# A change to a kernel

A Trainium2 kernel in Tile. Each change is traced through the code before it is run; then its result is given, and at the end why.

## The inputs

From the reference program:

~~~python
D_MODEL = 2048
BATCH = 1
SEQ = 256
DEPTH = 4
N_MIXERS = 4
N_SSD = (DEPTH + 3) // 4
N_FOX = (DEPTH + 2) // 4
N_MLA = (DEPTH + 1) // 4
N_S5 = DEPTH // 4
ALPHA = (2.0 * DEPTH) ** 0.25
BETA = (8.0 * DEPTH) ** -0.25
LN_EPS = 1e-5
RMS_EPS = 1e-6
Q_BLOCK = 128
SSD_EXPAND = 2
SSD_D_INNER = SSD_EXPAND * D_MODEL
SSD_HEADDIM = 64
SSD_HEADS = SSD_D_INNER // SSD_HEADDIM
SSD_GROUPS = 8
SSD_STATE = 128
SSD_CONV = 4
SSD_CHUNK = 128
SSD_CONV_DIM = SSD_D_INNER + 2 * SSD_GROUPS * SSD_STATE
SSD_IN_DIM = SSD_D_INNER + SSD_CONV_DIM + SSD_HEADS
DT_PROJ_SCALE = 0.1
FOX_HEADS = 16
FOX_HEAD_DIM = D_MODEL // FOX_HEADS
FOX_WIDTH = FOX_HEADS * FOX_HEAD_DIM
FOX_IN_DIM = 4 * FOX_WIDTH + FOX_HEADS
FGATE_PROJ_SCALE = 0.1
MLA_HEADS = 16
MLA_Q_RANK = 512
MLA_KV_RANK = 512
MLA_NOPE = 128
MLA_ROPE = 64
MLA_V = 128
MLA_WIDTH = MLA_HEADS * MLA_V
MLA_IN_DIM = MLA_Q_RANK + MLA_KV_RANK + MLA_ROPE + MLA_WIDTH
ROPE_BASE = 10000.0
S5_WIDTH = D_MODEL
S5_GROUP = 16
~~~

The reference program's inputs, by name, type and shape:

~~~text
x: float32 [1, 256, 2048]
positions: int32 [1, 256]
ln_g: float32 [4, 2048]
ln_b: float32 [4, 2048]
ssd_w_in: float32 [1, 2048, 10304]
ssd_conv_w: float32 [1, 4, 6144]
ssd_conv_b: float32 [1, 6144]
ssd_dt_bias: float32 [1, 64]
ssd_a_log: float32 [1, 64]
ssd_d: float32 [1, 64]
ssd_norm_w: float32 [1, 4096]
ssd_w_out: float32 [1, 4096, 2048]
fox_w_in: float32 [1, 2048, 8208]
fox_f_bias: float32 [1, 16]
fox_w_out: float32 [1, 2048, 2048]
mla_w_in: float32 [1, 2048, 3136]
mla_q_norm: float32 [1, 512]
mla_kv_norm: float32 [1, 512]
mla_w_q_up: float32 [1, 512, 3072]
mla_w_kv_up: float32 [1, 512, 4096]
mla_w_out: float32 [1, 2048, 2048]
s5_w_in: float32 [1, 2048, 4096]
s5_lambda_re: float32 [1, 128, 64]
s5_lambda_im: float32 [1, 128, 64]
s5_log_step: float32 [1, 128]
s5_b_re: float32 [1, 128, 64, 16]
s5_b_im: float32 [1, 128, 64, 16]
s5_c_re: float32 [1, 128, 16, 64]
s5_c_im: float32 [1, 128, 16, 64]
s5_d: float32 [1, 2048]
s5_w_glu: float32 [1, 2048, 2048]
s5_b_glu: float32 [1, 2048]
s5_w_out: float32 [1, 2048, 2048]
~~~

## The kernel

This version passes the check below. Parts that the changes do not touch are left out, as marked.

~~~python
import math
from contextlib import ExitStack
import numpy as np
import concourse.bass as bass
import concourse.tile as tile
from concourse import mybir
from concourse.masks import make_identity
F32 = mybir.dt.float32
F32R = mybir.dt.float32r
I32 = mybir.dt.int32
AF = mybir.ActivationFunctionType
ALU = mybir.AluOpType
AX = mybir.AxisListType
PSUM = bass.MemoryType.PSUM
P = 128
T = 256
D = 2048
KB = D // P
# ... lines 19 to 21 left out
BIG = 3.0e38
RSQRT_SEED = float(0x5F3759DF)
class Core:
    def __init__(self, tc, ctx, A):
        self.tc, self.nc, self.A = tc, tc.nc, A
        nc = self.nc
        pool = lambda name, bufs=1, **kw: ctx.enter_context(tc.tile_pool(name=name, bufs=bufs, **kw))
        self.cp = pool("consts")
        self.wp = pool("weights")
        self.hp = pool("hT")
        self.tp = pool("temps", 2)
        self.ps = pool("ps", 4, space=PSUM)
        self.dp = pool("dram", 1, space=bass.MemoryType.DRAM)
# ... lines 35 to 49 stand in the diff
        cm, st = (-1, 1) if keep_upper else (1, -1)
        self.nc.gpsimd.affine_select(m, m, [[0, blocks], [st, P]], ALU.is_ge, fill, base=0, channel_multiplier=cm)
        return m
    def block(self, src, n=2048):
        nc = self.nc
        out = []
        for i in range(2):
            r = self.wp.tile([P, n // 2], F32, tag="raw", bufs=7, name="raw")
            nc.sync.dma_start(r, src[:, i * (n // 2):(i + 1) * (n // 2)])
# ... lines 59 to 65 stand in the diff
        mm = self.nc.tensor.matmul
        mm(ps, s[0], m[0], start=first, stop=False)
        mm(ps, s[0], m[1], start=False, stop=False)
        mm(ps, s[1], m[0], start=False, stop=last)
    def acc(self, name="acc"):
# ... lines 71 to 81 stand in the diff
        for q, src in enumerate(srcs):
            halves = self.block(src, 4 * n)
            steps = [(i, j, t) for i in range(2) for j in range(2) for t in range(2)]
            if tail and q == len(srcs) - 1:
                steps.sort(key=lambda s: s[2])
            for i, j, t in steps:
                kb = 4 * q + 2 * i + j
                a = [x[kb0 + kb][:, t * P:(t + 1) * P] for x in aT]
# ... lines 90 to 96 stand in the diff
        for q, src in enumerate(srcs):
# ... lines 98 to 104 stand in the diff
                        end = kb == 4 * n - 1 and c % 2 == 1
# ... lines 106 to 111 stand in the diff
        seed = self.tp.tile([P, n], I32, tag=tag + "s", name="seed")
        nc.vector.tensor_scalar(seed, v.bitcast(I32), -0.5, RSQRT_SEED, op0=ALU.mult, op1=ALU.add)
        cur = seed.bitcast(F32)
# ... lines 115 to 127 left out
        nc.scalar.activation(e, a, AF.Exp, scale=-1.0)
# ... lines 129 to 142 left out
    def new_yT(self, pool, n=KB):
        yh = [pool.tile([P, T], F32R, name=f"yh{k}") for k in range(n)]
        yl = [pool.tile([P, T], F32R, name=f"yl{k}") for k in range(n)]
        return yh, yl
    def first_hT(self):
        nc, A = self.nc, self.A
        hT = self.new_hT()
        for q in range(4):
            raw = self.wp.tile([P, 4, T], F32, tag="raw", bufs=7, name="xraw")
# ... lines 152 to 156 left out
    def split(self, hi, lo, f):
        self.nc.scalar.copy(hi, f)
        self.nc.vector.tensor_tensor(lo, f, hi, op=ALU.subtract)
    def out_layer(self, li, parts, out=None):
        nc = self.nc
        hres = self.hres
        st = self.tp.tile([P, 2, 4, 6], F32, tag="bnst", name="bnst")
        for cb in range(4):
            ps = parts(cb)
# ... lines 166 to 180 left out
        hT = None if out is not None else self.new_hT()
        for c in range(4):
            cs = slice(c * 512, (c + 1) * 512)
# ... lines 184 to 186 left out
            if hT is not None:
                for half in range(2):
# ... lines 189 to 193 left out
                    for j in range(2):
                        kb = c * 4 + half * 2 + j
                        src = pt[:, j * T:(j + 1) * T]
                        g, b = self.gT[:, li, kb:kb + 1], self.bT[:, li, kb:kb + 1]
                        nc.scalar.activation(hT[0][kb], src, AF.Identity, bias=b, scale=g)
                        f = self.tp.tile([P, T], F32, tag="hf", name="hf")
                        nc.vector.tensor_scalar(f, src, g, b, op0=ALU.mult, op1=ALU.add)
# ... lines 201 to 211 stand in the diff
                eng.tensor_tensor(x, x, gb[0], op=ALU.mult)
                eng.tensor_tensor(x, x, gb[1], op=ALU.add)
                if out is not None:
                    nc.sync.dma_start(out[t * P:(t + 1) * P, cs], x)
        return hT
    def attend(self, lg, V, h, shift=None):
# ... lines 218 to 244 left out
def ssd(C, hT, out):
    nc, A = C.nc, C.A
    mm, tr = nc.tensor.matmul, nc.tensor.transpose
    G, E, NH = 8, 8, 64
    with C.tc.tile_pool(name="ssd", bufs=1) as sp, C.tc.tile_pool(name="ssd_t", bufs=1) as tp:
        arena = C.cp.tile([P, 4096], F32, tag="hres", name="arena")
        small = {}
        for k, shape in (("cw", [P, 48, 4]), ("cb", [P, 48]), ("nw", [P, 32]), ("dtb", [NH, 1]), ("alog", [NH, 1])):
# ... lines 253 to 273 left out
        def conv(src, ti, pool_tag, bufs):
            ps = C.acc("cps")
# ... lines 276 to 284 left out
        def decays():
# ... lines 286 to 295 left out
            for c in range(2):
                cs = slice(c * P, (c + 1) * P)
# ... lines 298 to 304 left out
        for g in range(G):
            zs = arena[:, 2048 + (g % 2) * 1024:2048 + (g % 2 + 1) * 1024].rearrange("p (t f) -> p t f", t=2)
            for t, ps in enumerate(C.proj_tok([A["ssd_z"][g, q] for q in range(4)], hT)):
                nc.scalar.activation(zs[:, t], ps, AF.Tanh, scale=0.5)
                nc.vector.scalar_tensor_tensor(zs[:, t], zs[:, t], 1.0, ps, op0=ALU.add, op1=ALU.mult)
# ... lines 310 to 316 stand in the diff
                nc.gpsimd.partition_broadcast(arena[:, r * 512:(r + 1) * 512], rows[32 * r:32 * r + 1])
            for c in range(2):
                for e in range(E):
# ... lines 320 to 325 left out
            for c in range(2):
                cs = slice(c * P, (c + 1) * P)
# ... lines 328 to 338 left out
            xs = tp.tile([P, 2, 512], F32, tag="xs", name="xs")
# ... lines 340 to 348 left out
            st = tp.tile([P, 512], F32, tag="st", name="st")
# ... lines 350 to 368 left out
            for half in range(2):
                pt = C.aux("ypt")
                for j in range(2):
                    for c in range(2):
                        k0 = (2 * half + j) * P
                        tr(pt[:, j * T + c * P:j * T + (c + 1) * P], xs[:, c, k0:k0 + P], C.ident)
                for j in range(2):
                    kb = 4 * g + 2 * half + j
# ... lines 377 to 383 stand in the diff
    H = 16
    with C.tc.tile_pool(name="fox", bufs=1) as fp, C.tc.tile_pool(name="fox_t", bufs=2) as tp, C.tc.tile_pool(name="s5p", bufs=1) as pp:
        C.lt = tp
        V = [fp.tile([P, 2, 512], F32, tag=f"V{g}", name=f"V{g}") for g in range(4)]
        def v_strip(cb):
            ps = C.proj_tok([A["fox_v"][cb, q] for q in range(4)], hT)
            for t in range(2):
                nc.scalar.copy(V[cb][:, t], ps[t])
        v_strip(0)
        fb = fp.tile([H, 1], F32, name="fb")
# ... lines 394 to 413 left out
        for h in range(H):
# ... lines 415 to 421 left out
            for nm in ("fox_q", "fox_k"):
                ps = C.acc(nm)
# ... lines 424 to 428 left out
            zps = C.acc("zps")
            C.proj_T(A["fox_z"][h], hT, zps[:, 0:T])
            th = tp.tile([P, T], F32, tag="th", name="th")
            nc.scalar.activation(th, zps[:, 0:T], AF.Tanh, scale=0.5)
            nc.vector.scalar_tensor_tensor(th, th, 1.0, zps[:, 0:T], op0=ALU.add, op1=ALU.mult)
            ck = tp.tile([P, 2, P], F32, tag="ck", name="ck")
            row = tp.tile([1, T], F32, tag="row", name="row")
            nc.gpsimd.dma_start(row, cum[h:h + 1, :])
            nc.gpsimd.partition_broadcast(ck.rearrange("p a b -> p (a b)"), row)
            ckm = tp.tile([P, 2, P], F32, tag="ckm", name="ckm")
            nc.gpsimd.tensor_tensor(ckm, ck, C.mask_lo, op=ALU.add)
            lps = C.aux("lps")
            mm = nc.tensor.matmul
            mm(lps[:, 0:128], q[:, 0:128], k[:, 0:128], start=True, stop=True)
            mm(lps[:, 128:256], q[:, 128:256], k[:, 128:256], start=True, stop=True)
            mm(lps[:, 256:384], q[:, 128:256], k[:, 0:128], start=True, stop=True)
            lg = tp.tile([P, 384], F32, tag="lg", name="lg")
            sc = P ** -0.5
# ... lines 447 to 449 left out
            y = tp.tile([P, T], F32, tag="yf", name="yf")
# ... lines 451 to 466 left out
def mla(C, hT, out):
    nc, A = C.nc, C.A
    H, R, NR = 16, 64, 512
    mm = nc.tensor.matmul
    with C.tc.tile_pool(name="mla", bufs=1) as mp, C.tc.tile_pool(name="mla_t", bufs=2) as tp:
        C.lt = tp
        pos_i = mp.tile([P, 2], I32, name="pos_i")
        nc.gpsimd.dma_start(pos_i, A["pos"])
        frq = mp.tile([P, 32], F32, name="frq")
        nc.gpsimd.dma_start(frq, A["inv_freq"])
        qn = mp.tile([P, 2, 4], F32, name="qn")
        nc.gpsimd.dma_start(qn, A["mla_nT"])
        pos = mp.tile([P, 2], F32, name="pos")
# ... lines 480 to 507 left out
        c0 = 0
        for si, n in enumerate(LAT_STRIPS):
            ps = C.proj_tok([A[f"mla_lat{si}"][q] for q in range(4)], hT, n=n)
# ... lines 511 to 549 left out
        zs = [mp.tile([P, T], F32, name=f"zs{h}") for h in range(H)]
        for h in range(H):
            zps = C.acc("zps")
            C.proj_T(A["mla_z"][h], hT, zps[:, 0:T])
            th = tp.tile([P, T], F32, tag="th", name="th")
# ... lines 555 to 557 left out
        for s in range(2):
            ps = C.proj_tok([A["mla_qr"][s, 0]], latT[0])
# ... lines 560 to 567 left out
        sc = (P + R) ** -0.5
        for g in range(4):
            qs, ks = [], []
# ... lines 571 to 578 left out
            for c in range(4):
# ... lines 580 to 583 left out
                lps = C.aux("lps")
                for d, qt, kt in ((0, 0, 0), (1, 1, 1), (2, 1, 0)):
                    o, a, e = lps[:, d * P:(d + 1) * P], slice(qt * P, (qt + 1) * P), slice(kt * P, (kt + 1) * P)
                    mm(o, q[:, a], k[:, e], start=True, stop=False)
                    mm(o, qr[:, a], kr_[:, e], start=False, stop=True)
                lg = tp.tile([P, 384], F32, tag="lg", name="lg")
                nc.vector.scalar_tensor_tensor(lg[:, 0:256], lps[:, 0:256], sc, C.mask_lo.rearrange("p a b -> p (a b)"), op0=ALU.mult, op1=ALU.subtract)
                nc.vector.tensor_scalar(lg[:, 256:384], lps[:, 256:384], sc, None, op0=ALU.mult)
                o = C.attend(lg, V, c)
                y = tp.tile([P, T], F32, tag="yf", name="yf")
                nc.vector.scalar_tensor_tensor(y, o[:, 0:T], 0.5, zs[h], op0=ALU.mult, op1=ALU.mult)
                C.split(yT[0][h], yT[1][h], y)
        return C.out_layer(2, lambda cb: C.proj_tok([A["mla_o"][cb, q] for q in range(4)], yT, tail=cb == 3), out)
LN2_HI = 0.693359375
LN2_LO = math.log(2.0) - LN2_HI
def s5_params(C, sp):
    nc, A = C.nc, C.A
# ... lines 601 to 612 stand in the diff
    s2k, ki = ki, ki.bitcast(I32)
    def expm1(x):
        V.tensor_scalar(x, x, -88.1, 88.8, op0=ALU.max, op1=ALU.min)
        V.tensor_scalar(k, x, 1.0 / math.log(2.0), ROUND, op0=M, op1=Ad)
        V.tensor_scalar(k, k, ROUND, None, op0=Sb)
# ... lines 618 to 625 left out
    V.scalar_tensor_tensor(step, pm, 1.0, s2k, op0=Ad, op1=M)
    V.tensor_tensor(ar, lre, step, op=M)
    V.tensor_tensor(ai, lim, step, op=M)
    expm1(ar)
    V.tensor_tensor(e1, pm, s2k, op=M)
    V.tensor_tensor(er, e1, s2k, op=Ad)
    V.scalar_tensor_tensor(e1, s2k, -1.0, e1, op0=Ad, op1=Ad)
    reduce_angle(nc, r, k, ai)
    h, h2 = ar, ai
    V.tensor_scalar(h, r, 0.5, None, op0=M)
    V.tensor_tensor(h2, h, h, op=M)
# ... lines 637 to 639 left out
    V.scalar_tensor_tensor(sn, sn, 1.0, h, op0=Ad, op1=M)
    V.tensor_scalar(cs, h2, -1.0 / math.factorial(14), None, op0=M)
    for n in (12, 10, 8, 6, 4, 2):
        V.scalar_tensor_tensor(cs, cs, (-1.0) ** (n // 2) / math.factorial(n), h2, op0=Ad, op1=M)
    cm = h
# ... lines 645 to 651 stand in the diff
    V.scalar_tensor_tensor(br, cm, 1.0, er, op0=Ad, op1=M)
    V.scalar_tensor_tensor(bi, sn, -1.0, er, op0=M, op1=M)
    V.scalar_tensor_tensor(u, cm, 1.0, e1, op0=Ad, op1=M)
    V.tensor_tensor(u, u, cm, op=Ad)
    V.tensor_tensor(qr, lre, lre, op=M)
    V.tensor_tensor(qi, lim, lim, op=M)
    V.tensor_tensor(qr, qr, qi, op=Ad)
    V.reciprocal(cs, qr)
    w = e1
    V.tensor_tensor(qr, u, lre, op=M)
    V.scalar_tensor_tensor(w, bi, -1.0, lim, op0=M, op1=M)
    V.tensor_tensor(qr, qr, w, op=Ad)
    V.tensor_tensor(qr, qr, cs, op=M)
    V.scalar_tensor_tensor(qi, bi, -1.0, lre, op0=M, op1=M)
# ... lines 666 to 672 stand in the diff
        G.tensor_tensor(pw[:, n, 0], u, w, op=Sb)
# ... lines 674 to 702 stand in the diff
        G.tensor_tensor(t0[:, :, 0], bre, q(qi), op=M)
        G.tensor_tensor(t1[:, :, 0], bim, q(qr), op=M)
        G.tensor_tensor(bb[:, 1], t0[:, :, 0], t1[:, :, 0], op=Ad)
        d = bd[n % 2]
# ... lines 707 to 888 stand in the diff
def body(tc, A, out, layers=(0, 1, 2, 3)):
    nc = tc.nc
    with ExitStack() as ctx:
# ... lines 892 to 898 stand in the diff
        for n, li in enumerate(layers):
            hT = LAYERS[li](C, hT, out if n == len(layers) - 1 else None)
def t_blocks(w, m=P):
    K, Cn = w.shape
    return np.ascontiguousarray(w.reshape(K // P, P, Cn // m, m).transpose(2, 1, 0, 3).reshape(Cn // m, P, K // P * m))
def k_blocks(w, n=512):
    K, Cn = w.shape
    return np.ascontiguousarray(w.reshape(K // 512, 4, P, Cn // n, n).transpose(3, 0, 2, 1, 4).reshape(Cn // n, K // 512, P, 4 * n))
def prep(inp):
# ... lines 908 to 933 left out
    c0 = 0
# ... lines 935 to 950 left out
    u = w[:, :D].reshape(D, 4, 4, P).transpose(0, 2, 1, 3).reshape(D, D)
    o["s5_u"], o["s5_z"] = k_blocks(u), t_blocks(w[:, D:])
    o["s5_glu"], o["s5_o"] = t_blocks(g["s5_w_glu"][0]), k_blocks(g["s5_w_out"][0])
    o["s5_dT"] = np.ascontiguousarray(g["s5_d"][0].reshape(KB, P).T)
# ... lines 955 to 962 stand in the diff
    o["s5_bc"] = np.ascontiguousarray(np.stack(bc).reshape(4, P, 16, 4, 16).transpose(2, 1, 0, 3, 4))
    return o
def kernel(**inputs):
# ... lines 966 to 969 left out
    A = {k[3:]: nc.dram_tensor(k, v.shape, mybir.dt.from_np(v.dtype), kind="ExternalInput").ap() for k, v in arrays.items()}
# ... lines 971 to 975 left out
~~~

## The check

Each version is built for the chip and then run in the instruction-level simulator with its race detector on. The run must end, and the outputs must be finite and agree with the reference within bounds. A version can fail by a data race, a semaphore race, a deadlock, NaN or inf, wrong values, a read of memory that it has not written, or a refusal by the build. The simulator fills memory that was never written with NaN and refuses most reads of bytes that still belong to an earlier tile. Tile gives a tile its slot at its first write; tiles of one tag take their slots in the order in which the code first writes them, while other ready work may be reordered; a deadlock over slots is found when the kernel is built. The race detector takes semaphore waits and drains, with what follows from them, as order. Queue order serves between TensorE's matmuls and transposes, except in the row-tile case below; on another engine it does not order a compute instruction's write after an earlier compute instruction's read, whatever the distance. It also counts as data races, when nothing orders them, two engines on one PSUM bank and 32-partition quadrant, reads included; two matmuls from different row tiles of one tiling mode into one bank and quadrant; and two Pool instructions in which different Q7 cores both read or both write the same 16 partitions, the cores being counted from each operand's start partition. A wait on an engine's compute instruction covers its earlier compute instructions. Most reads of SBUF or PSUM bytes last written under another tensor's name are refused, padding included.

## Change 1, to the kernel above

~~~diff
--- before.py
+++ after.py
@@ -35,15 +35,19 @@
         self.ident = self.cp.tile([P, P], F32, name="ident")
         make_identity(nc, self.ident)
         self.hres = None
+        self.share_lo = False
         self.gT = self.cp.tile([P, 4, KB], F32, name="gT")
         self.bT = self.cp.tile([P, 4, KB], F32, name="bT")
     def load_small(self):
         nc, A = self.nc, self.A
         nc.gpsimd.dma_start(self.gT, A["ln_gT"])
         nc.gpsimd.dma_start(self.bT, A["ln_bT"])
-    def load_res(self):
+    def load_res(self, src):
         self.hres = self.cp.tile([P, 2, D], F32, tag="hres", name="hres")
-        self.nc.gpsimd.dma_start(self.hres, self.A["x"].rearrange("(t p) d -> p t d", p=P))
+        self.nc.gpsimd.dma_start(self.hres, src.rearrange("(t p) d -> p t d", p=P))
+    def store_res(self):
+        self.res_d = self.dp.tile([T, D], F32, name="res_d")
+        self.nc.gpsimd.dma_start(self.res_d.rearrange("(t p) d -> p t d", p=P), self.hres)
     def causal(self, fill, keep_upper, blocks=2):
         m = self.cp.tile([P, blocks, P], F32, name="mask_up" if keep_upper else "mask_lo")
         self.nc.gpsimd.memset(m, 0.0)
@@ -59,7 +63,7 @@
             hi = self.wp.tile([P, n // 2], F32R, tag="whi", bufs=4, name="whi")
             lo = self.wp.tile([P, n // 2], F32R, tag="wlo", bufs=4, name="wlo")
             nc.scalar.copy(hi, r)
-            nc.vector.tensor_tensor(lo, r, hi, op=ALU.subtract)
+            (nc.gpsimd if self.share_lo and i else nc.vector).tensor_tensor(lo, r, hi, op=ALU.subtract)
             out.append((hi, lo))
         return out
     def mm3(self, ps, s, m, first, last):
@@ -71,11 +75,15 @@
         return self.ps.tile([P, 512], F32, tag="acc", bufs=4, name=name)
     def aux(self, name="aux"):
         return self.ps.tile([P, 512], F32, tag="aux", bufs=4, name=name)
-    def proj_T(self, src, hT, ps, m=P):
+    def proj_T_steps(self, src, hT, ps, m=P):
         for i, w in enumerate(self.block(src, KB * m)):
             for j in range(8):
                 kb = 8 * i + j
                 self.mm3(ps, [x[:, j * m:(j + 1) * m] for x in w], [x[kb] for x in hT], kb == 0, kb == KB - 1)
+                yield
+    def proj_T(self, src, hT, ps, m=P):
+        for _ in self.proj_T_steps(src, hT, ps, m):
+            pass
     def proj_tok(self, srcs, aT, n=512, kb0=0, nkb=None, tail=False):
         ps = [self.acc("pt0"), self.acc("pt1")]
         nkb = nkb or 4 * len(srcs)
@@ -90,7 +98,7 @@
                 w = [x[:, j * n:(j + 1) * n] for x in halves[i]]
                 self.mm3(ps[t][:, :n], a, w, kb == 0, kb == nkb - 1)
         return ps
-    def proj_Tk(self, srcs, aT, kb0=0):
+    def proj_Tk(self, srcs, aT, each=None):
         ps = [self.acc("pk0"), self.acc("pk1")]
         mm = self.nc.tensor.matmul
         n = len(srcs)
@@ -98,7 +106,7 @@
             for i, w in enumerate(self.block(src)):
                 for j in range(2):
                     kb = 4 * q + 2 * i + j
-                    a = [x[kb0 + kb] for x in aT]
+                    a = [x[kb] for x in aT]
                     for c in range(4):
                         o = ps[c // 2][:, (c % 2) * T:(c % 2 + 1) * T]
                         ws = [x[:, j * 512 + c * P:j * 512 + (c + 1) * P] for x in w]
@@ -106,6 +114,8 @@
                         mm(o, ws[0], a[0], start=kb == 0 and c % 2 == 0, stop=False)
                         mm(o, ws[0], a[1], start=False, stop=False)
                         mm(o, ws[1], a[0], start=False, stop=end)
+                if each is not None:
+                    each()
         return [ps[c // 2][:, (c % 2) * T:(c % 2 + 1) * T] for c in range(4)]
     def rsqrt(self, v, n, tag):
         nc = self.nc
@@ -201,11 +211,10 @@
                         nc.vector.tensor_tensor(hT[1][kb], f, hT[0][kb], op=ALU.subtract)
         for c in range(4):
             cs = slice(c * 512, (c + 1) * 512)
-            gb = []
-            for nm_ in ("ln_g", "ln_b"):
-                bc = self.tp.tile([P, 512], F32, tag=nm_, name=nm_, bufs=1)
-                nc.gpsimd.dma_start(bc, self.A[nm_][li:li + 1, cs].to_broadcast([P, 512]))
-                gb.append(bc)
+            bc = self.wp.tile([P, 2, 512], F32, tag="raw", bufs=7, name="gb")
+            gb = [bc[:, 0], bc[:, 1]]
+            for i, nm_ in enumerate(("ln_g", "ln_b")):
+                nc.gpsimd.dma_start(gb[i], self.A[nm_][li:li + 1, cs].to_broadcast([P, 512]))
             for t in range(2):
                 x = hres[:, t, cs]
                 eng = nc.gpsimd if out is None else nc.vector
@@ -310,7 +319,7 @@
             if g == 0:
                 decays()
             seg = arena[:, 0:2048].rearrange("p (e c l) -> p e c l", e=E, c=2)
-            rows = C.tp.tile([P, 512], F32, tag="ln_g", name="rows", bufs=1)
+            rows = tp.tile([P, 512], F32, tag="rows", name="rows", bufs=1)
             for r in range(4):
                 nc.gpsimd.dma_start(rows[32 * r:32 * r + 1], acsT[g * E + 2 * r:g * E + 2 * r + 2, :])
             for r in range(4):
@@ -377,7 +386,7 @@
                     src, w = pt[:, j * T:(j + 1) * T], nw[:, kb:kb + 1]
                     nc.scalar.activation(yT[0][kb], src, AF.Copy, scale=w)
                     nc.vector.scalar_tensor_tensor(yT[1][kb], src, w, yT[0][kb], op0=ALU.mult, op1=ALU.subtract)
-        C.load_res()
+        C.load_res(A["x"])
         return C.out_layer(0, lambda cb: C.proj_tok([A["ssd_o"][cb, q] for q in range(8)], yT, tail=cb == 3), out)
 def fox(C, hT, out):
     nc, A = C.nc, C.A
@@ -601,12 +610,12 @@
     V, G = nc.vector, nc.gpsimd
     M, Ad, Sb = ALU.mult, ALU.add, ALU.subtract
     NJ = 64
-    C.W_d = C.dp.tile([16, P, 1024], F32, name="W_d")
-    C.P_d = C.dp.tile([16, P, 1024], F32, name="P_d")
-    C.T_d = C.dp.tile([16, 8, 16, 8, P], F32, name="T_d")
-    C.A_d = C.dp.tile([P, 4, NJ], F32, name="A_d")
-    work = sp.tile([P, 16, NJ], F32, tag="wt", name="work")
-    lre, lim, ls, k, r, pm, ki, ar, ai, e1, er, sn, cs, u = (work[:, i] for i in range(14))
+    C.W_d = C.dp.tile([4, 2, P, 2, 512], F32, name="W_d")
+    C.P_d = C.dp.tile([4, 2, 64, 4, 4, 2, 64], F32, name="P_d")
+    C.T_d = C.dp.tile([4, 2, 4, 16, 4, 4, 64], F32, name="T_d")
+    C.A_d = C.dp.tile([P, 4, 2, 2, NJ], F32, name="A_d")
+    work = [sp.tile([P, 8, NJ], F32, tag="st", name="work", bufs=2) for _ in range(2)]
+    lre, lim, ls, k, r, pm, ki, ar, ai, e1, er, sn, cs, u = (work[i // 8][:, i % 8] for i in range(14))
     qr, qi = sp.tile([P, NJ], F32, name="qr"), sp.tile([P, NJ], F32, name="qi")
     for t, n in ((lre, "s5_lre"), (lim, "s5_lim"), (ls, "s5_ls")):
         G.dma_start(t, A[n])
@@ -645,7 +654,7 @@
     V.scalar_tensor_tensor(cm, sn, -2.0, sn, op0=M, op1=M)
     V.scalar_tensor_tensor(sn, cs, 1.0, sn, op0=Ad, op1=M)
     V.tensor_scalar(sn, sn, 2.0, None, op0=M)
-    pw = sp.tile([P, 9, 2, NJ], F32, name="pw")
+    pw = sp.tile([P, 5, 2, NJ], F32, name="pw")
     V.memset(pw[:, 0, 0], 1.0)
     V.memset(pw[:, 0, 1], 0.0)
     br, bi = pw[:, 1, 0], pw[:, 1, 1]
@@ -666,7 +675,7 @@
     V.tensor_tensor(w, u, lim, op=M)
     V.tensor_tensor(qi, qi, w, op=Sb)
     V.tensor_tensor(qi, qi, cs, op=M)
-    for n in range(2, 9):
+    for n in range(2, 5):
         a, b = pw[:, n - 1, 0], pw[:, n - 1, 1]
         G.tensor_tensor(u, a, br, op=M)
         G.tensor_tensor(w, b, bi, op=M)
@@ -674,29 +683,44 @@
         G.tensor_tensor(u, a, bi, op=M)
         G.tensor_tensor(w, b, br, op=M)
         G.tensor_tensor(pw[:, n, 1], u, w, op=Ad)
-    a8 = sp.tile([P, 4, NJ], F32, tag="pn", name="a8")
-    for n in range(2):
-        G.tensor_copy(a8[:, n], pw[:, 8, 0])
-    G.tensor_copy(a8[:, 2], pw[:, 8, 1])
-    G.tensor_scalar(a8[:, 3], pw[:, 8, 1], -1.0, 0.0, op0=M, op1=Ad)
-    nc.sync.dma_start(C.A_d, a8)
-    zero = sp.tile([P, 1024], F32, tag="st", name="zero")
+    for n in range(4):
+        at = sp.tile([P, 2, 2, NJ], F32, tag="pn", name="at", bufs=2)
+        for c in range(2):
+            G.tensor_copy(at[:, 0, c], pw[:, 4, 0] if n == 0 else qa[0])
+        if n == 0:
+            qa, qb = (u, pm), (k, r)
+            G.tensor_copy(qa[0], pw[:, 4, 0])
+            G.tensor_copy(qa[1], pw[:, 4, 1])
+        G.tensor_copy(at[:, 1, 0], qa[1])
+        G.tensor_scalar(at[:, 1, 1], qa[1], -1.0, 0.0, op0=M, op1=Ad)
+        nc.sync.dma_start(C.A_d[:, n], at)
+        if n < 3:
+            G.tensor_tensor(qb[0], qa[0], pw[:, 4, 0], op=M)
+            G.tensor_tensor(w, qa[1], pw[:, 4, 1], op=M)
+            G.tensor_tensor(qb[0], qb[0], w, op=Sb)
+            G.tensor_tensor(qb[1], qa[0], pw[:, 4, 1], op=M)
+            G.tensor_tensor(w, qa[1], pw[:, 4, 0], op=M)
+            G.tensor_tensor(qb[1], qb[1], w, op=Ad)
+            qa, qb = qb, qa
+    zero = sp.tile([P, 512], F32, tag="wt", name="zero", bufs=2)
     G.memset(zero, 0.0)
-    for n in range(16):
-        nc.sync.dma_start(C.T_d[n].rearrange("s i a b -> (s i) (a b)"), zero)
+    for f in range(4):
+        for k in range(2):
+            nc.sync.dma_start(C.T_d[f].rearrange("e s i h b f -> (e s i) (h b f)")[:, k * 512:(k + 1) * 512], zero)
     bd = [sp.tile([P, 4, 2, 32], F32, name=f"bd{n}") for n in range(2)]
     for t in bd:
         G.memset(t, 0.0)
     yield
     for n in range(16):
+        ft, gh = n // 4, n % 4
         js = slice(4 * n, 4 * n + 4)
-        bc = sp.tile([P, 4, 4, 16], F32, tag="bc", name="bc")
+        bc = sp.tile([P, 4, 4, 16], F32, tag="bc", name="bc", bufs=2)
         nc.sync.dma_start(bc, A["s5_bc"][n])
         bre, bim, cre, cim = (bc[:, i] for i in range(4))
         q = lambda x: x[:, js, None].to_broadcast([P, 4, 16])
         bb = sp.tile([P, 2, 4, 16], F32, tag="bb", name="bb")
-        t0 = sp.tile([P, 4, 9, 16], F32, tag="t0", name="t0")
-        t1 = sp.tile([P, 4, 9, 16], F32, tag="t1", name="t1")
+        t0 = sp.tile([P, 4, 5, 16], F32, tag="t0", name="t0")
+        t1 = sp.tile([P, 4, 5, 16], F32, tag="t1", name="t1")
         G.tensor_tensor(t0[:, :, 0], bre, q(qr), op=M)
         G.tensor_tensor(t1[:, :, 0], bim, q(qi), op=M)
         G.tensor_tensor(bb[:, 0], t0[:, :, 0], t1[:, :, 0], op=Sb)
@@ -707,182 +731,233 @@
         for b in range(2):
             rows = slice(64 * b, 64 * b + 64)
             G.tensor_copy(d[rows, :, :, 16 * b:16 * b + 16], bb[rows].rearrange("p c j i -> p j c i"))
-        def outer(dst, re, im, nk, rev, swap):
-            pk = pw[:, 0:8][:, ::-1] if rev else pw
+        def outer(dst, re, im, nk, rev):
+            pk = pw[:, 0:4][:, ::-1] if rev else pw
             L = lambda c: pk[:, :, c, js].rearrange("p k j -> p j k")[:, :, :, None].to_broadcast([P, 4, nk, 16])
             X = lambda x: x[:, :, None, :].to_broadcast([P, 4, nk, 16])
             a, b = t0[:, :, 0:nk], t1[:, :, 0:nk]
             G.tensor_tensor(a, L(0), X(re), op=M)
             G.tensor_tensor(b, L(1), X(im), op=M)
-            G.tensor_tensor(dst[:, :, 0], a, b, op=Ad)
+            G.tensor_tensor(dst[:, 0], a, b, op=Ad)
             a, b = t0[:, :, 0:nk], t1[:, :, 0:nk]
             G.tensor_tensor(a, L(0), X(im), op=M)
             G.tensor_tensor(b, L(1), X(re), op=M)
-            if swap:
-                G.tensor_tensor(dst[:, :, 1], b, a, op=Sb)
+            if rev:
+                G.tensor_tensor(dst[:, 1], a, b, op=Sb)
             else:
-                G.tensor_tensor(dst[:, :, 1], a, b, op=Sb)
-        st = sp.tile([P, 4, 2, 8, 16], F32, tag="st", name="wn")
-        outer(st, bb[:, 0], bb[:, 1], 8, True, False)
-        wt = sp.tile([P, 4, 2, P], F32, tag="wt", name="wt")
-        for jj in range(2):
-            wp = C.aux("wp").rearrange("p (j b c f) -> p j b c f", j=2, b=2, c=2)
-            for j in range(2):
+                G.tensor_tensor(dst[:, 1], b, a, op=Sb)
+        st = sp.tile([P, 2, 4, 4, 16], F32, tag="st", name="wn", bufs=2)
+        outer(st, bb[:, 0], bb[:, 1], 4, True)
+        wp = C.aux("wp").rearrange("p (q b c f) -> p q b c f", q=2, b=2, c=2)
+        for qq in range(2):
+            for c in range(2):
+                nc.tensor.transpose(wp[:, qq, :, c, :], st[:, c, 2 * qq:2 * qq + 2].rearrange("p e s i -> p (e s i)"), C.ident)
+        wt = sp.tile([P, 512], F32, tag="wt", name="wt", bufs=2)
+        nc.scalar.copy(wt, wp.rearrange("p q b c f -> p (q b c f)"))
+        nc.sync.dma_start(C.W_d[ft, gh // 2, :, gh % 2], wt)
+        pn = sp.tile([P, 2, 4, 5, 16], F32, tag="pn", name="pn", bufs=2)
+        outer(pn, cre, cim, 5, False)
+        for c in range(2):
+            for b in range(2):
+                nc.sync.dma_start(C.P_d[ft, c, :, gh, :, b], pn[64 * b:64 * b + 64, c, :, 1:5].rearrange("p j r i -> p j (r i)"))
+        kp = C.aux("kp")
+        for e in range(2):
+            for qq in range(2):
                 for c in range(2):
-                    nc.tensor.transpose(wp[:, j, :, c, :], st[:, 2 * jj + j, c].rearrange("p s i -> p (s i)"), C.ident)
-            nc.scalar.copy(wt[:, 2 * jj:2 * jj + 2].rearrange("p j b f -> p (j b f)"), wp.rearrange("p j b c f -> p (j b c f)"))
-        nc.sync.dma_start(C.W_d[n], wt.rearrange("p j b f -> p (j b f)"))
-        pn = sp.tile([P, 4, 2, 9, 16], F32, tag="pn", name="pn")
-        outer(pn, cre, cim, 9, False, True)
-        nc.sync.dma_start(C.P_d[n].rearrange("p (a f) -> p a f", a=8), pn[:, :, :, 1:9].rearrange("p j c r i -> p (j c) (r i)"))
-        kp = C.aux("kp")
-        for j in range(4):
-            for c in range(2):
-                nc.tensor.matmul(kp[:, j * 32:(j + 1) * 32], pn[:, j, c, 0:8].rearrange("p r i -> p (r i)"), d[:, j, c], start=c == 0, stop=c == 1)
-        ks = sp.tile([P, 2, P], F32, tag="ks", name="ks")
-        V.tensor_copy(ks[:, 0], kp[:, 0:P])
-        nc.tensor.transpose(kp[:, 128:256], ks[:, 0], C.ident)
-        V.tensor_copy(ks[:, 1], kp[:, 128:256])
-        for s in range(8):
-            nc.sync.dma_start(C.T_d[n, s].rearrange("i a f -> a i f")[:, :, s * 16:], ks[:, 1, 0:(8 - s) * 16])
+                    nc.tensor.matmul(kp[64 * e:64 * e + 64, qq * 32:(qq + 1) * 32], pn[:, c, 2 * qq + e, 0:4].rearrange("p r i -> p (r i)"),
+                                     d[:, 2 * qq + e, c], start=c == 0, stop=c == 1)
+        ks = sp.tile([P, 64], F32, tag="ks", name="ks", bufs=2)
+        V.tensor_copy(ks, kp[:, 0:64])
+        nc.tensor.transpose(kp[0:64, 128:256], ks, C.ident)
+        kt = sp.tile([64, 2, 64], F32, tag="kt", name="kt", bufs=2)
+        V.tensor_copy(kt, kp[0:64, 128:256].rearrange("p (e f) -> p e f", e=2))
+        for s in range(4):
+            for e in range(2):
+                nc.sync.dma_start(C.T_d[ft, e, s, :, gh].rearrange("i b f -> b i f")[:, :, s * 16:], kt[:, e, 0:(4 - s) * 16])
         yield
 def s5(C, hT, out):
     nc, A = C.nc, C.A
     mm, tr = nc.tensor.matmul, nc.tensor.transpose
-    L, NC = 8, 32
+    L, NC = 4, 64
     if C.W_d is None:
         with C.tc.tile_pool(name="s5p", bufs=1) as pp:
             for _ in s5_params(C, pp):
                 pass
+    C.store_res()
     with C.tc.tile_pool(name="s5", bufs=1) as sp, C.tc.tile_pool(name="s5_t", bufs=1) as tp:
         dT = sp.tile([P, KB], F32, name="dT")
         bg = sp.tile([P, KB], F32, name="bg")
         nc.gpsimd.dma_start(dT, A["s5_dT"])
         nc.gpsimd.dma_start(bg, A["s5_bgT"])
-        a8 = sp.tile([P, 4, 64], F32, name="a8s")
-        nc.gpsimd.dma_start(a8, C.A_d)
-        X = sp.tile([P, NC + 1, 2, 64], F32, name="X")
-        nc.gpsimd.memset(X[:, 0], 0.0)
+        a4 = sp.tile([P, 4, 2, 2, 4, 16], F32, name="a4s")
+        nc.gpsimd.dma_start(a4.rearrange("p n k c f j -> p (n k c f j)"), C.A_d.rearrange("p n k c j -> p (n k c j)"))
+        X = [C.cp.tile([P, 2, 2, 16, NC], F32, tag="hres", name="X0"), sp.tile([P, 2, 2, 16, NC], F32, name="X1")]
         uX, U = [], []
         def mats(src):
             t = C.wp.tile([P, 1024], F32, tag="raw", bufs=7, name="mats")
             nc.sync.dma_start(t, src)
             return t
-        for ft in range(4):
+        def scan(hf):
+            x = X[hf].rearrange("p c f j (m k) -> p c f j m k", k=4)
+            v = nc.vector
+            def mac(dst, src, n, fs, w):
+                shape = [P, 2, 16 * len(fs)] + ([w] if w else [])
+                f0, f1 = 2 * hf + fs[0], 2 * hf + fs[-1] + 1
+                ar, ai = (a4[:, n, i, :, f0:f1].rearrange("p c f j -> p c (f j)") for i in range(2))
+                if w:
+                    ar, ai = (z[:, :, :, None].to_broadcast(shape) for z in (ar, ai))
+                t = tp.tile([P, 2, 512], F32, tag="sc", name="sc", bufs=2)
+                size = 32 * len(fs) * (w or 1)
+                t0, t1 = ((t[:, i, 0:size].rearrange("p (c j m) -> p c j m", c=2, m=w) if w else
+                           t[:, i, 0:size].rearrange("p (c j) -> p c j", c=2)) for i in range(2))
+                v.tensor_tensor(t0, src, ar, op=ALU.mult)
+                v.tensor_tensor(t1, src[:, ::-1], ai, op=ALU.mult)
+                v.tensor_tensor(t0, t0, t1, op=ALU.add)
+                v.tensor_tensor(dst, dst, t0, op=ALU.add)
+            for k in range(1, 4):
+                for f in range(2):
+                    mac(x[:, :, f, :, :, k], x[:, :, f, :, :, k - 1], 0, (f,), 16)
+                    yield
+            fj = lambda m: x[:, :, :, :, m, 3].rearrange("p c f j -> p c (f j)")
+            for m in range(1, 16):
+                mac(fj(m), fj(m - 1), 3, (0, 1), 0)
+                if m % 2:
+                    yield
+            for k in range(3):
+                for f in range(2):
+                    mac(x[:, :, f, :, 1:, k], x[:, :, f, :, 0:15, 3], k, (f,), 15)
+                    yield
+        def u_strip(ft, each):
             x = sp.tile([P, L, 4, NC], F32, tag=f"ux{ft}", name=f"ux{ft}")
-            for gq, ps in enumerate(C.proj_Tk([A["s5_u"][ft, q] for q in range(4)], hT)):
-                eng = nc.scalar.copy if gq % 2 else nc.vector.tensor_copy
-                eng(x[:, :, gq], ps.rearrange("p (c s) -> p s c", s=L))
-            ut = tp.tile([P, 8, L, 16], F32, tag="ut", name="ut")
-            for hf in range(2):
+            for gq, ps in enumerate(C.proj_Tk([A["s5_u"][ft, q] for q in range(4)], hT, each)):
+                nc.scalar.copy(x[:, :, gq], ps.rearrange("p (c s) -> p s c", s=L))
+            ut = tp.tile([P, 2, 8, L, 16], F32, tag="ut", name="ut")
+            for hq in range(2):
                 tp1 = C.aux("tp1")
-                for s in range(4):
-                    tr(tp1[:, s * P:(s + 1) * P], x[:, 4 * hf + s].rearrange("p a c -> p (a c)"), C.ident)
-                src = tp1.rearrange("p (s g i) -> p s g i", s=4, g=8)
-                dst = ut[:, :, 4 * hf:4 * hf + 4].rearrange("p g s i -> p s g i")
-                (nc.scalar.copy if hf else nc.vector.tensor_copy)(dst, src)
-            un = sp.tile([P, 8, P], F32, tag=f"un{ft}", name=f"un{ft}")
-            for hf in range(2):
+                for s in range(L):
+                    tr(tp1[:, s * P:(s + 1) * P], x[:, s, 2 * hq:2 * hq + 2].rearrange("p a c -> p (a c)"), C.ident)
+                src = tp1.rearrange("p (s g i) -> p s g i", s=L, g=8)
+                nc.vector.tensor_copy(ut[:, hq].rearrange("p g s i -> p s g i"), src)
+            un = sp.tile([P, 4, 4, NC], F32, tag=f"un{ft}", name=f"un{ft}")
+            for hq in range(2):
                 tp2 = C.aux("tp2")
                 for g in range(4):
-                    tr(tp2[:, g * P:(g + 1) * P], ut[:, 4 * hf + g].rearrange("p s i -> p (s i)"), C.ident)
-                (nc.scalar.copy if hf else nc.vector.tensor_copy)(un[:, 4 * hf:4 * hf + 4].rearrange("p g c -> p (g c)"), tp2)
+                    tr(tp2[:, g * P:(g + 1) * P], ut[:, hq, 2 * g:2 * g + 2].rearrange("p e s i -> p (e s i)"), C.ident)
+                nc.scalar.copy(un[:, :, 2 * hq:2 * hq + 2].rearrange("p g a c -> p g (a c)"), tp2.rearrange("p (g c) -> p g c", g=4))
             uX.append(x)
             U.append(un)
-            for hf in range(2):
-                vp = C.aux("vp")
-                for g2 in range(2):
-                    w = mats(C.W_d[4 * ft + 2 * hf + g2]).rearrange("p (g q b c f) -> p g q b c f", g=2, q=2, b=2, c=2)
-                    for g in range(2):
-                        for q in range(2):
-                            for c in range(2):
-                                for b in range(2):
-                                    gi = 2 * g2 + g
-                                    c0 = ((gi * 2 + q) * 2 + c) * NC
-                                    mm(vp[64 * b:64 * b + 64, c0:c0 + NC], w[:, g, q, b, c],
-                                       un[:, 4 * hf + gi, (2 * q + b) * NC:(2 * q + b + 1) * NC], start=True, stop=True)
-                src = vp.rearrange("p (j c k) -> p c j k", j=8, c=2)
-                j0 = (8 * ft + 4 * hf) * 2
-                dst = X[:, 1:, :, j0:j0 + 8].rearrange("p k c j -> p c j k")
-                for c in range(2):
-                    (nc.scalar.copy if c else nc.vector.tensor_copy)(dst[:, c], src[:, c])
-        def scan():
-            ar2, ai2 = a8[:, 0:2], a8[:, 2:4]
-            for c in range(NC - 1):
-                p, n = X[:, c + 1], X[:, c + 2]
-                t = tp.tile([P, 2, 2, 64], F32, tag="sc", name="sc", bufs=2)
-                nc.vector.tensor_tensor(t[:, 0], p, ar2, op=ALU.mult)
-                nc.vector.tensor_tensor(t[:, 1], p[:, ::-1], ai2, op=ALU.mult)
-                nc.vector.tensor_tensor(t[:, 0], t[:, 0], t[:, 1], op=ALU.add)
-                nc.vector.tensor_tensor(n, n, t[:, 0], op=ALU.add)
-        scan()
-        zs = [sp.tile([P, T], F32, name=f"zs{k}") for k in range(KB)]
-        def z_tile(kb):
-            zps = C.acc("zps")
-            C.proj_T(A["s5_z"][kb], hT, zps[:, 0:T])
-            th = tp.tile([P, T], F32, tag="th", name="th", bufs=2)
-            nc.scalar.activation(th, zps[:, 0:T], AF.Tanh, scale=0.5)
-            nc.vector.scalar_tensor_tensor(zs[kb], th, 1.0, zps[:, 0:T], op0=ALU.add, op1=ALU.mult)
-        for kb in range(KB):
-            z_tile(kb)
-        yh, yl = [None] * KB, [None] * KB
-        for ft in range(4):
-            yt = tp.tile([P, L, 8, 16], F32, tag="ut", name="yt")
-            yp = [C.aux("yp0"), C.aux("yp1")]
-            for n2 in range(4):
-                n = 4 * ft + n2
-                tm = mats(C.T_d[n].rearrange("s i a b -> (s i) (a b)")).rearrange("p (g q b f) -> p g q b f", g=2, q=2, b=2)
-                pm = mats(C.P_d[n]).rearrange("p (g q c f) -> p g q c f", g=2, q=2, c=2)
+            for h2 in range(2):
+                w = mats(C.W_d[ft, h2].rearrange("p g f -> p (g f)")).rearrange("p (g q b c f) -> p g q b c f", g=2, q=2, b=2, c=2)
+                vp = [C.aux("vp0"), C.aux("vp1")]
                 for g in range(2):
-                    g8 = 2 * n2 + g
-                    j = (8 * ft + g8) * 2
                     for q in range(2):
-                        o = [yp[b][:, (g8 * 2 + q) * NC:(g8 * 2 + q + 1) * NC] for b in range(2)]
-                        for b in range(2):
-                            mm(o[b], tm[:, g, q, b], U[ft][:, g8, (2 * q + b) * NC:(2 * q + b + 1) * NC], start=True, stop=False)
                         for c in range(2):
                             for b in range(2):
-                                rows = slice(64 * b, 64 * b + 64)
-                                mm(o[b], pm[rows, g, q, c], X[rows, 0:NC, c, j + q], start=False, stop=c == 1)
-            ys = tp.tile([P, 8, 2, 2, NC], F32, tag="ys", name="ys")
-            for b in range(2):
-                src = yp[b].rearrange("p (g q c) -> p (g q) c", g=8, q=2)
-                (nc.scalar.copy if b else nc.vector.tensor_copy)(ys[:, :, :, b].rearrange("p g q c -> p (g q) c"), src)
-            for hf in range(2):
-                yp2 = C.aux("yp2")
+                                for e in range(2):
+                                    rows = slice(64 * e, 64 * e + 64)
+                                    c0 = ((g * 2 + q) * 2 + c) * NC
+                                    mm(vp[e][64 * b:64 * b + 64, c0:c0 + NC], w[rows, g, q, b, c], un[rows, 2 * h2 + g, 2 * q + b],
+                                       start=True, stop=True)
+                for e in range(2):
+                    src = vp[e].rearrange("p (j c k) -> p j c k", j=4, c=2)
+                    dst = X[ft // 2][:, :, ft % 2, 8 * h2 + e:8 * h2 + 8:2].rearrange("p c j k -> p j c k")
+                    (nc.scalar.copy if e else nc.vector.tensor_copy)(dst, src)
+        u_strip(0, None)
+        u_strip(1, None)
+        C.share_lo = True
+        sa, sb = scan(0), scan(1)
+        u_strip(2, lambda: next(sa, None))
+        u_strip(3, lambda: next(sa, None))
+        for _ in sa:
+            pass
+        zs = [sp.tile([P, 4, T], F32, tag=f"zs{k}", name=f"zs{k}") for k in range(4)]
+        zs = [zs[k // 4][:, k % 4] for k in range(KB)]
+        def z_tiles():
+            for kb in range(KB):
+                zps = C.acc("zps")
+                yield from C.proj_T_steps(A["s5_z"][kb], hT, zps[:, 0:T])
+                th = tp.tile([P, T], F32, tag="th", name="th", bufs=4)
+                nc.scalar.activation(th, zps[:, 0:T], AF.Tanh, scale=0.5)
+                nc.vector.scalar_tensor_tensor(zs[kb], th, 1.0, zps[:, 0:T], op0=ALU.add, op1=ALU.mult)
+        yh, yl = [None] * KB, [None] * KB
+        def y_tiles():
+            for ft in range(4):
+                xs = sp.tile([P, 2, 16, NC], F32, tag="xs", name="xs")
+                for b in range(2):
+                    for c in range(2):
+                        nc.sync.dma_start(xs[64 * c:64 * c + 64, b], X[ft // 2][64 * b:64 * b + 64, c, ft % 2])
+                tm = mats(C.T_d[ft].rearrange("e s i h b f -> (e s i) (h b f)")).rearrange("p (g q b f) -> p g q b f", g=4, q=2, b=2)
+                yp = [C.aux("yp0"), C.aux("yp1")]
                 for g in range(4):
-                    tr(yp2[:, g * P:(g + 1) * P], ys[:, 4 * hf + g].rearrange("p q b c -> p (q b c)"), C.ident)
-                src = yp2.rearrange("p (g r i) -> p g r i", g=4, r=L)
-                dst = yt[:, :, 4 * hf:4 * hf + 4].rearrange("p r g i -> p g r i")
-                (nc.scalar.copy if hf else nc.vector.tensor_copy)(dst, src)
-            yf = [tp.tile([P, T], F32, tag=f"yf{gq}", name=f"yf{gq}") for gq in range(4)]
-            for hf in range(2):
-                yp3 = C.aux("yp3")
-                for r in range(4):
-                    tr(yp3[:, r * P:(r + 1) * P], yt[:, 4 * hf + r].rearrange("p g i -> p (g i)"), C.ident)
-                src = yp3.rearrange("p (r a c) -> p a r c", r=4, a=4)
+                    if g % 2 == 0:
+                        pm = mats(C.P_d[ft].rearrange("c p h j b f -> (c p) h (j b f)")[:, g:g + 2]).rearrange(
+                            "p (g q e b f) -> p g q e b f", g=2, q=2, e=2, b=2)
+                    for q in range(2):
+                        for b in range(2):
+                            for e in range(2):
+                                rows = slice(64 * e, 64 * e + 64)
+                                c0 = ((g % 2) * 4 + 2 * q + b) * NC
+                                o = yp[g // 2][rows, c0:c0 + NC]
+                                mm(o, tm[rows, g, q, b], U[ft][rows, g, 2 * q + b], start=True, stop=False)
+                                mm(o[:, 1:], pm[:, g % 2, q, e, b], xs[:, b, 4 * g + 2 * q + e, 0:NC - 1], start=False, stop=True)
+                            yield
+                ys = tp.tile([P, 4, 4, NC], F32, tag="sc", name="ys", bufs=2)
+                for k in range(2):
+                    (nc.scalar.copy if k else nc.vector.tensor_copy)(ys[:, 2 * k:2 * k + 2].rearrange("p g a c -> p (g a c)"), yp[k])
+                yt = tp.tile([P, 2, L, 8, 16], F32, tag="ut", name="yt")
+                for hq in range(2):
+                    yp2 = C.aux("yp2")
+                    for g in range(4):
+                        tr(yp2[:, g * P:(g + 1) * P], ys[:, g, 2 * hq:2 * hq + 2].rearrange("p a c -> p (a c)"), C.ident)
+                    src = yp2.rearrange("p (g r i) -> p g r i", g=8, r=L)
+                    (nc.scalar.copy if hq else nc.vector.tensor_copy)(yt[:, hq].rearrange("p r g i -> p g r i"), src)
+                yf = [tp.tile([P, T], F32, tag=f"yf{gq}", name=f"yf{gq}") for gq in range(4)]
+                for hq in range(2):
+                    yp3 = C.aux("yp3")
+                    for r in range(L):
+                        tr(yp3[:, r * P:(r + 1) * P], yt[:, hq, r].rearrange("p g i -> p (g i)"), C.ident)
+                    src = yp3.rearrange("p (r a c) -> p a r c", r=L, a=2)
+                    for a in range(2):
+                        gq = 2 * hq + a
+                        kb = 4 * gq + ft
+                        dst = yf[gq].rearrange("p (c r) -> p r c", r=L)
+                        nc.vector.scalar_tensor_tensor(dst, uX[ft][:, :, gq], dT[:, kb:kb + 1], src[:, a], op0=ALU.mult, op1=ALU.add)
+                h4 = sp.tile([P, 4, T], F32R, tag=f"ux{ft}", name=f"yh4{ft}")
+                l4 = sp.tile([P, 4, T], F32R, tag=f"un{ft}", name=f"yl4{ft}")
                 for gq in range(4):
                     kb = 4 * gq + ft
-                    dst = yf[gq].rearrange("p (c r) -> p r c", r=L)[:, 4 * hf:4 * hf + 4]
-                    nc.vector.scalar_tensor_tensor(dst, uX[ft][:, 4 * hf:4 * hf + 4, gq], dT[:, kb:kb + 1], src[:, gq], op0=ALU.mult, op1=ALU.add)
-            h4 = sp.tile([P, 4, T], F32R, tag=f"ux{ft}", name=f"yh4{ft}")
-            l4 = sp.tile([P, 4, T], F32R, tag=f"un{ft}", name=f"yl4{ft}")
-            for gq in range(4):
-                kb = 4 * gq + ft
-                yh[kb], yl[kb] = h4[:, gq], l4[:, gq]
-                nc.scalar.activation(yf[gq], yf[gq], AF.Gelu_apprx_tanh)
-                C.split(yh[kb], yl[kb], yf[gq])
+                    yh[kb], yl[kb] = h4[:, gq], l4[:, gq]
+                    nc.scalar.activation(yf[gq], yf[gq], AF.Gelu_apprx_tanh)
+                    C.split(yh[kb], yl[kb], yf[gq])
+                yield
+        zg, yg = z_tiles(), y_tiles()
+        for i in range(4 * 16):
+            next(zg)
+            if i % 5 == 4:
+                next(sb, None)
+        n = 0
+        for i, _ in enumerate(zg):
+            if i % 5 == 4:
+                next(sb, None)
+            while n * 192 < i * 68:
+                next(yg, None)
+                n += 1
+        for _ in yg:
+            pass
+        C.share_lo = False
         y2 = C.new_hT()
+        order = [4 * gq + ft for ft in range(4) for gq in range(4)]
         for kb in range(KB):
             gps = C.acc("gps")
             C.proj_T(A["s5_glu"][kb], (yh, yl), gps[:, 0:T])
-            s = tp.tile([P, T], F32, tag="th", name="sg", bufs=2)
+            s = tp.tile([P, T], F32, tag="th", name="sg", bufs=4)
             nc.scalar.activation(s, gps[:, 0:T], AF.Sigmoid, bias=bg[:, kb:kb + 1])
-            y = tp.tile([P, T], F32, tag="yg", name="yg", bufs=2)
+            y = tp.tile([P, T], F32, tag="th", name="yg", bufs=4)
             nc.vector.tensor_tensor(y, yh[kb], yl[kb], op=ALU.add)
             nc.vector.scalar_tensor_tensor(s, s, 0.5, zs[kb], op0=ALU.mult, op1=ALU.mult)
             nc.vector.tensor_tensor(y, y, s, op=ALU.mult)
             C.split(y2[0][kb], y2[1][kb], y)
+        C.load_res(C.res_d)
         return C.out_layer(3, lambda cb: C.proj_tok([A["s5_o"][cb, q] for q in range(4)], y2, tail=cb == 3), out)
 LAT_STRIPS = (364, 362, 362)
 LAYERS = {0: ssd, 1: fox, 2: mla, 3: s5}
@@ -892,7 +967,7 @@
         C = Core(tc, ctx, A)
         hT = C.first_hT()
         if layers[0] != 0:
-            C.load_res()
+            C.load_res(A["x"])
         C.load_small()
         C.W_d = None
         C.mask_lo = C.causal(BIG, False)
@@ -955,8 +1030,8 @@
     o["s5_bgT"] = np.ascontiguousarray(g["s5_b_glu"][0].reshape(KB, P).T)
     def pairs(a):
         r = a.shape[2:]
-        a = a.reshape((2, 2, 32, 64) + r)
-        return np.ascontiguousarray(np.moveaxis(a, (1, 3, 2, 0), (0, 1, 2, 3)).reshape((P, 64) + r))
+        a = a.reshape((2, 2, 16, 2, 64) + r)
+        return np.ascontiguousarray(np.moveaxis(a, (1, 4, 2, 0, 3), (0, 1, 2, 3, 4)).reshape((P, 64) + r))
     o["s5_lre"], o["s5_lim"] = pairs(g["s5_lambda_re"][0]), pairs(g["s5_lambda_im"][0])
     o["s5_ls"] = pairs(np.broadcast_to(g["s5_log_step"][0][:, None], (P, 64)))
     bc = [pairs(g["s5_b_re"][0]), pairs(g["s5_b_im"][0])] + [pairs(g[k][0].transpose(0, 2, 1)) for k in ("s5_c_re", "s5_c_im")]
~~~

### Trace

1. Hunks in order.
 - Core: `share_lo`, `load_res(src)`, and `store_res` to a DRAM tile `res_d`.
 - `block`: the `lo` subtract goes to Pool for the second half when shared.
 - `proj_T_steps` yields after each kb; `proj_Tk` calls `each` after each half block.
 - `out_layer`: `ln_g`/`ln_b` (2 KiB each, temps) move into one `raw` slot.
 - ssd: `rows` moves to its own tag in `ssd_t`.
 - s5_params: DRAM layouts, `work` in two `st` tiles, powers up to 4, table `at`, and W, P and T rebuilt for L=4.
 - s5: X in two halves, X0 in tag `hres`, blocked scan, interleaved z and y, larger `sc`, new `xs`, `th` with 4 buffers.
 - prep: `pairs` splits off the parity e of a group.

2. `store_res`: does it read `hres` before X0 takes the slot? `C.store_res()` stands ahead of X0's first write (the `vp` copies in `u_strip(0)`), and the slot has one buffer, so X0 waits for that DMA. `C.load_res(C.res_d)` comes after the last `xs` load. All of `res_d` was written by one DMA. Closed by the tag.

3. `gb` in `raw`: [P,2,512] is 4096 B, the size of the largest other `raw` tiles. Both halves are written before `eng.tensor_tensor` reads them, and the slot frees after those reads. No cycle, since `raw` readers are the split ops, these ops and matmuls that stand earlier in the code.

4. `pairs`: group = 64·x0+32·x1+2·x2+x3; partition = 64·x1+state; j = 4·x2+2·x0+x3. With n = x2, j within n is 2·qq+e, as used in `st[:, c, 2 * qq:2 * qq + 2]` and in `d[:, 2 * qq + e, c]`. Consistent.

5. Powers: `qa=(u,pm)`, `qb=(k,r)`, scratch `w=e1`, all distinct slices of `work`. n=0 stores A^4, n=1 A^8, n=2 A^12, n=3 A^16. `for k in range(2)` rebinds k only after `qb` captured it and after the last `expm1`. The signs of `at[:, 1]` match old rows 2 and 3. The old `swap` branches map onto `rev` with the same operand order.

6. K and T: `kp[64e:64e+64, qq*32..]` takes K=128, M=64. Each c pair closes before the next `start` in those quadrants. The transpose of `ks` [128,64] gives [64,128], rows (qq,b,i), columns (e,r,i). At s=3 the DMA moves 16 columns to offset 48, at s=0 64 columns to offset 0. The lower part comes from `zero`, written before.

7. vp: could two row tiles share a bank? `vp[e]` is one PSUM tile per e, so row tile 64e has its own bank. Columns reach ((1·2+1)·2+1)·64+64 = 512. The copy to `8*h2+e:8*h2+8:2` gives 4 j, equal to (g,q). Clear.

8. yp: `o = yp[g // 2][rows, ...]` takes row tile e into partitions 64e on, so quadrants 0-1 see only e=0 and quadrants 2-3 only e=1. The K=128 matmul that follows is of another tiling mode. `start` sets the bits of 64 columns, and columns 1 to 63 then accumulate; the next group's clear comes after both. Chunk 0 needs no state, and chunk c reads X[c-1] through `0:NC - 1`. No conflict.

9. Scan: k=1..3 use table 0. The chain over m at k=3 uses table 3 (A^16). The fix-up of k=0..2 uses table k (A^4(k+1)). With w=16 the temporary holds 512 elements, with w=15 480, with w=0 64, all within `t[:, i]`. Sum over chunks is right.

10. Interleave: `sb` has 6+8+6=20 yields. The first 64 z steps give 12 calls, and eight more come by i=39. The y generator yields 17 per ft, and ft=2 begins after 34 of 68, near i=96, so X1 is finished in the code. `ys` follows the last `sc` temporary. `order` is unused.

11. Pool subtract in `block`: r, hi and lo are all SBUF at partition 0, with no PSUM, so the same Q7 core serves the same partitions. Legal.

12. Space in s5p: new 4096 (st)+512+2560 (pw)+5120 (pn)+4096 (wt)+2048+2048 (bc)+512+2560 (t0, t1)+512+1024 = 25088 B, under the old 27136. ssd: +2048 −4096. Both fit.

13. Space in s5, per partition. `s5`: dT and bg 128, a4s 4096, X1 16384, ux 4·4096=16384, un 16384, zs 4·4096=16384, xs 2·16·64·4=8192; total 77952. `s5_t`: sc 2·4096=8192, ut 4096, th 4·1024=4096, yf 4·1024=4096; total 20480. Together 98432. The old sum was about 85600, so growth is near 12.8 KB against 4 KB freed by `ln_g`/`ln_b`.

14. Is there room? Outside: `raw` 7·4096=28672, `whi` 16384, `wlo` 16384, making 61440; `hres` 16384; ident 512, gT and bT 512, mask_lo 1024. hT holds sixteen hi and sixteen lo tiles of [P,256] in 4 bytes: 32768 with one buffer (its constructor is left out, but `hT[0][kb]` and `hT[1][kb]` are both written and read). Temps: `hf` 2·1024=2048, bnst 2·192=384.

15. Sum: 98432+61440=159872; +16384=176256; +2048=178304; +32768=211072; +2432=213504 B. The Trainium skill's SBUF page gives 224 KiB active less 16 KiB of descriptor scratch, that is about 208 KiB, or about 212,800 B. The printed tiles alone pass it by about 700 B, and the left-out temps can only add. The same sum for the old version is about 204.8 kB, which fits. Pools `s5` and `s5_t` are open together with all of Core's pools, so nothing overlaps.

16. Weighing: indices, banks, row tiles, scan powers and slot orders agree. The one fault found is space, met at the build before any simulation. Its doubt is the narrow margin, with the page's figure given as approximate and one constructor unseen. The forecast is that the build will refuse the s5 pools for lack of SBUF; should space suffice, a pass is likely, the riskiest access then being the `yp` accumulation closed by `rows` in step 8.

Verdict before the run: the build refuses it (chance of passing: 45 in 100).

### Result

The version was refused by the build.

~~~text
ValueError: Not enough space for pool "s5_t" with 20 kb per partition, max_allocated=0 in MemoryType.SB. There was 18.40625 kb per partition left
  Pool allocated at kernel.py:787
  line 1048, in kernel: body(tc, A, out)
  line 966, in body: with ExitStack() as ctx:
~~~

## Trying a fix

Steps 13 to 15 found this. Their "s5_t" total of 20480 B (sc, ut, th, yf) is the requested 20 kb; 18.40625 kb was left. At least 1.59375 kb must go. Returning `th` from four to two 1024 B buffers frees 2 kb and keeps every layout.

~~~diff
--- before.py
+++ after.py
@@ -877,5 +877,5 @@
                 zps = C.acc("zps")
                 yield from C.proj_T_steps(A["s5_z"][kb], hT, zps[:, 0:T])
-                th = tp.tile([P, T], F32, tag="th", name="th", bufs=4)
+                th = tp.tile([P, T], F32, tag="th", name="th", bufs=2)
                 nc.scalar.activation(th, zps[:, 0:T], AF.Tanh, scale=0.5)
                 nc.vector.scalar_tensor_tensor(zs[kb], th, 1.0, zps[:, 0:T], op0=ALU.add, op1=ALU.mult)
@@ -951,7 +951,7 @@
             gps = C.acc("gps")
             C.proj_T(A["s5_glu"][kb], (yh, yl), gps[:, 0:T])
-            s = tp.tile([P, T], F32, tag="th", name="sg", bufs=4)
+            s = tp.tile([P, T], F32, tag="th", name="sg", bufs=2)
             nc.scalar.activation(s, gps[:, 0:T], AF.Sigmoid, bias=bg[:, kb:kb + 1])
-            y = tp.tile([P, T], F32, tag="th", name="yg", bufs=4)
+            y = tp.tile([P, T], F32, tag="th", name="yg", bufs=2)
             nc.vector.tensor_tensor(y, yh[kb], yl[kb], op=ALU.add)
             nc.vector.scalar_tensor_tensor(s, s, 0.5, zs[kb], op0=ALU.mult, op1=ALU.mult)
~~~

The pool falls to 18 kb, leaving 0.40625 kb. `sg` and `yg` of one kb need two live slots together; the next `sg` waits only for reads that stand earlier, and `z_tiles` keeps one `th` live, so no slot cycle arises. The build stopped before simulation, so the real risk is a hidden fault in the new layouts, chiefly the `yp` accumulation mixing a 64-row and a 128-row matmul. The recounted indices and scan powers agree, which favours a pass. Chance of passing: 80 in 100.

The patched version passed the check.

The run confirms that the 2 kb taken from `th` let all pools fit, and that the change's new layouts, scan and interleave pass the check; it was not run on a chip. The patch cures the fault. It gives up buffers: before the change `th` and `yg` had two each, and now `sg` and `yg` share two, so a new `sg` waits for the previous one's last read. No other pool needs mending.

## Why change 1 failed

A pool must fit beside every pool open with it.

Pool `s5` takes 77952 B against 67200 before. The growth is `xs` 8192 and `a4s` +3072, less 512 for X, whose other half sits in the `hres` slot. `s5_t` grew by 2048, and `ln_g` and `ln_b` gave back 4096 of those 12800 B. The net 8704 B exceed by 1632 the roughly 7072 B spare that protected the earlier kernel.

On a chip. The build refuses this version, so no program exists and nothing reaches a chip.

The trace in hindsight. Steps 13 to 15 decided it: they summed every live pool together instead of only the new tiles. Recounted, 77952, 20480, 98432, 213504 and the old 85632 and 204800 agree with the code.

Step 15's excess of about 700 B is a lower bound; the actual shortage is 1632 B. With its limit of about 212,800 B, the remaining 900 B or so would belong to tiles outside its sum (those in left-out lines, as it foresaw, and the printed `seed`, whose width is not shown), though the message does not state that limit. Step 14 rested on the unseen hT constructor.

The result settles the space doubt. For the failing version the scan, row-tile and interleave steps were not run; the patched version, with the s5 code unchanged except for the buffers of `th`, went through the check.

To carry over. When a change enlarges a layer's tiles or adds buffers, add up in bytes every pool open at that point, long-lived constants included, and compare the total with the SBUF limit. A few KiB freed elsewhere need not cover the growth.
